# A change to a kernel

A Trainium2 kernel in raw Bass. Each change is traced through the code before it is run; then its result is given, and at the end why.

## The inputs

From the reference program:

~~~python
D_MODEL = 1024
BATCH = 1
SEQ = 512
DEPTH = 1
HGRN_KDIM = 128
HGRN_VDIM = 128
HGRN_HEADS = D_MODEL // HGRN_KDIM
HGRN_WIDTH = HGRN_HEADS * HGRN_KDIM
GLA_CHUNK = 64
SG_CHUNK = 128
SG_GROUP_CH = 128
SG_GROUPS = D_MODEL // SG_GROUP_CH
SG_WIDTH = SG_GROUPS * SG_GROUP_CH
IN_SPLITS = (HGRN_WIDTH, HGRN_WIDTH, HGRN_WIDTH, HGRN_WIDTH, HGRN_WIDTH,
             SG_WIDTH, SG_WIDTH, SG_WIDTH, D_MODEL, D_MODEL)
IN_WIDTH = 5 * HGRN_WIDTH + 3 * SG_WIDTH + 2 * D_MODEL
RMS_EPS = 1e-6
LN_EPS = 1e-5
LB_FLOOR = 1e-20
DEPTH_2 = 2
GRID_W = 64
CTX_LEN = 256
N_MIXERS = 2
BLK = 128
WINDOW = 128
ROPE_BASE = 10000.0
EPS = 1e-6
NEG_INF = -1e30
A_HEADS = 16
A_KV_HEADS = 4
A_GROUP = A_HEADS // A_KV_HEADS
A_HEAD_DIM = 64
A_WIDTH = A_HEADS * A_HEAD_DIM
A_KV_WIDTH = A_KV_HEADS * A_HEAD_DIM
A_IN = A_WIDTH + 2 * A_KV_WIDTH + A_WIDTH
B_HEADS = 16
B_NOPE = 64
B_ROPE = 32
B_V = 64
B_Q_RANK = 256
B_KV_RANK = 128
B_WIDTH = B_HEADS * B_V
_drawn_inputs = setup_inputs
def setup_inputs(seed=0):
    out = dict(first_inputs(seed))
    for name, value in second_inputs(seed + 1).items():
        if name != "x":
            out[name + "_2"] = value
    return out
def setup_inputs(seed=0):
    import zlib
    import numpy as np
    out = dict(_drawn_inputs(seed))
    spreads = {}
    factors = {'gnorm_w': 3.68,
     'ln_w': 5.623,
     'ln_b': 8.0,
     'b_s': 3.073,
     'norm_g_0_2': 8.0,
     'ada_b_0_2': 3.962,
     'a_sinks_0_2': 8.0,
     'norm_g_1_2': 8.0,
     'ada_b_1_2': 5.299,
     'b_q_norm_1_2': 8.0,
     'b_kv_norm_1_2': 8.0}
    for name, (base, spread) in spreads.items():
        noise = np.random.default_rng([zlib.crc32(name.encode()), seed]).standard_normal(out[name].shape)
        drawn = base * np.exp(spread * noise) if base else spread * noise
        out[name] = __import__('jax').numpy.asarray(drawn.astype(out[name].dtype))
    for name, factor in factors.items():
        out[name] = (out[name] * factor).astype(out[name].dtype)
    return out
~~~

## The kernel

This version passes the check below. Parts that the changes do not touch are left out, as marked.

~~~python
import concourse.bass as bass
from concourse import mybir
from contextlib import ExitStack
F32 = mybir.dt.float32
F32R = mybir.dt.float32r
U8 = mybir.dt.uint8
ACT = mybir.ActivationFunctionType
ALU = mybir.AluOpType
AX = mybir.AxisListType
P = 128
D = 1024
KT = D // P
S = 512
NT = S // P
C = 256
HEADS = 8
PAIRS = HEADS // 2
GCH = 8
STRIP = 256
# ... lines 20 to 24 left out
HEAD_STRIPS = ("q", "v", "ff", "ada", "ada", "fb", "i", "ada", "ada", "ga")
GATE_STRIPS = ("u|gb", "u|gb")
# ... lines 27 to 38 stand in the diff
B_QK = B_NOPE + B_ROPE
ALL = C + S
# ... lines 41 to 44 left out
class Phase:
    def __init__(self, before, iters, strips, counted=True):
        self.iters, self.strips = iters, strips
        self.split = [i for i, s in enumerate(strips) if s != "ada"]
        self.n0 = before.n0 + before.iters * len(before.strips) if before else 0
        self.k0 = before.k0 + before.iters * len(before.split) if before else 0
        self.a0 = before.a0 + before.iters * (len(before.strips) - len(before.split)) if before else 0
        self.per = 2 * len(self.split) if counted else 0
        self.t0 = before.t0 + before.iters * before.per if before else 0
        assert len(strips) % 2 == 0 and len(self.split) % 2 == 0
        self.last = before.strips[-2:] if before else ()
    def n(self, it, s):
        return len(self.strips) * it + (self.n0 + s)
    def k(self, it, s):
        return len(self.split) * it + (self.k0 + sum(i < s for i in self.split))
    def t(self, it, s):
        return self.per * it + (self.t0 + 2 * sum(i < s for i in self.split) * (self.per > 0))
    def w(self, s):
        return sum(i < s for i in self.split) % 2
    def j(self, s):
        return sum(i < s and i not in self.split for i in range(len(self.strips)))
# ... lines 66 to 71 stand in the diff
        place = {"at": (nc.sbuf_base + 63) // 64 * 64}
        def at(name, shape, dtype, offset):
            return nc.alloc_sbuf_tensor_at(name, shape, dtype, offset=offset)
        def region(nbytes):
            start = place["at"]
            place["at"] += (nbytes + 31) // 32 * 32
            assert place["at"] <= nc.sbuf_usable_end, place["at"] - nc.sbuf_usable_end
            return start
        KB = 1024
        r_raw, r_w = region(16 * KB), region(32 * KB)
        r_h, r_ya, r_yb = region(32 * KB), region(32 * KB), region(32 * KB)
        raw = at("raw", [P, 2, 2048], F32, r_raw)
# ... lines 84 to 95 left out
        a_diag = at("a_diag", [P, 2, NT, P], F32, r_ya + 16 * KB)
        a_128 = at("a_128", [P, 2, NT, P], F32, r_ya + 20 * KB)
# ... lines 98 to 104 stand in the diff
        f_b = at("f_b", [P, 2, S], F32, r_yb + 24 * KB)
        k_two = at("k_two", [P, 2, S], F32, r_yb + 24 * KB)
        k_sum = at("k_sum", [P, 2, S], F32, r_yb + 28 * KB)
        tot_a = at("tot_a", [P, 2, S], F32, r_yb + 28 * KB)
        r_vs = region(16 * KB)
        r_y = region(16 * KB)
        r_tmp = region(8 * KB)
        r_s = region(20 * KB)
# ... lines 113 to 199 left out
        kv_st = at("kv_st", [P, 3, NT + NC], F32, r_masks + 288)
        fw2 = at("fw2", [P, KT + 1], F32, r_masks + 384)
# ... lines 202 to 208 stand in the diff
        masks = at("masks", [P, 7, P], U8, r_masks)
        masks_f = at("masks_f", [P, 7, P], F32, r_ya)
        vec_rows = at("vec_rows", [P, P], F32, r_tmp)
        vec = at("vec", [P, P], F32, region(512))
# ... lines 213 to 218 left out
        VROWS = rows
        N_CONST = 16 * (3 + len(ROW))
# ... lines 221 to 231 stand in the diff
        c_sig = at("c_sig", [P, 2, KT], F32, region(64))
        r_gms = region(64)
        g_ms = at("g_ms", [P, 2, 2 * NT], F32, r_gms)
        x0_st = at("x0_st", [P, 3, NT], F32, r_gms)
# ... lines 236 to 243 stand in the diff
        v_stat = at("v_stat", [P, NT, 2], F32, r_mv)
        v_rstd = at("v_rstd", [P, NT], F32, r_mv + 32)
        ln_rows = at("ln_rows", [P, P], F32, r_tmp + 512)
        ln_cols = at("ln_cols", [P, 2 * GCH], F32, r_mv + 64)
        sink8 = at("sink8", [P, A_HEADS], F32, region(64))
        mods = at("mods", [P, 2, KT], F32, region(64))
        ps = ctx.enter_context(nc.psum_tensor("ps", [P, 8, S], F32))
        def sem(name):
            return ctx.enter_context(nc.semaphore(name))
        s_raw = [sem("s_raw0"), sem("s_raw1")]
        s_hi = sem("s_hi")
        s_lo = sem("s_lo")
        s_proj = sem("s_proj")
        s_ada = sem("s_ada")
        s_adasb = sem("s_adasb")
        s_adasum = sem("s_adasum")
        s_adaev = sem("s_adaev")
# ... lines 261 to 267 left out
        s_setup = sem("s_setup")
        s_lbx = sem("s_lbx")
        s_x = [sem(f"s_xin{n}") for n in range(NT)]
        s_aw = s_x[0:2]
# ... lines 272 to 301 left out
        s_wsum = sem("s_wsum")
        s_mix = sem("s_mix")
        s_yb = sem("s_yb")
# ... lines 305 to 404 left out
        w_in = t["w_in"][0, :, :].rearrange("(k p) n -> p k n", p=P)
        IN = {n: i * D for i, n in enumerate(
            ("q", "ff", "fb", "i", "ga", "u", "v", "gb", "ma", "mb"))}
        ada0 = t["ada_w_0_2"].rearrange("(k p) n -> p k n", p=P)
        ada1 = t["ada_w_1_2"].rearrange("(k p) n -> p k n", p=P)
# ... lines 410 to 417 stand in the diff
        a_kv = Phase(a_q, 1, ("k", "v"))
        a_g = Phase(a_kv, 2, ("g", "g"))
        a_out = Phase(a_g, 2, ("o", "o"))
        b_in = Phase(a_out, 1, ("cq", "kv"))
        b_g = Phase(b_in, 2, ("g", "g"))
        b_v = Phase(b_g, 1, ("v", "v"), counted=False)
# ... lines 424 to 429 stand in the diff
            return list(range(NC)) + (list(range(max(i - 1, NC), min(i + 2, NC + NT))) if i >= NC else [])
        QUADS = [(g, i) for g in range(A_KV) for i in range(NC + NT)]
        BLOCKS = [[(g, b) for b in quad_blocks(i)] for g, i in QUADS]
        FIRST = [sum(len(b) for b in BLOCKS[:x]) for x in range(A_QUADS + 1)]
# ... lines 434 to 441 left out
        def k_of(a, slot, n=STRIP):
            return a[:, slot, 0:KT * n].rearrange("p (k n) -> p k n", k=KT)
# ... lines 444 to 449 left out
        def _(sp):
            sp.dma_start(ident[:, :], t["ident"]).then_inc(s_const, 16)
            for n in range(NT):
                sp.dma_start(x_tok[:, n, :], t["x"][0, n * P:(n + 1) * P, :]).then_inc(s_x[n], 16)
            sp.dma_start(k_of(raw, 0), w_in[:, :, IN[HEAD_STRIPS[0]]:IN[HEAD_STRIPS[0]] + STRIP]).then_inc(s_raw[0], 32)
            for name in tuple(ROW)[5:]:
                sp.dma_start(vec_rows[ROW[name][0]:sum(ROW[name]), :], vector(name)).then_inc(s_const, 16)
# ... lines 457 to 479 stand in the diff
            sp.dma_start(bs_all[:, :, :].rearrange("p g t -> p (g t)"), t["b_s"].rearrange("o g t -> o (g t)").partition_broadcast(P)).then_inc(s_lnp, 16)
            for it in range(1, PAIRS):
                heads_it(it)
            for it in range(gates.iters):
# ... lines 484 to 487 left out
            def merge_it(it):
                c = it * STRIP
                for s, kind in enumerate(MERGE_STRIPS):
                    if kind in ("ma", "mb"):
                        src = w_in[:, :, bass.ds(c + IN[kind], STRIP)]
                    else:
                        src = (wpa if kind == "pa" else wpb)[:, :, bass.ds(c, STRIP)]
# ... lines 495 to 505 stand in the diff
            sp.dma_start(x_again[:, :, :], t["x"][0, :, :].rearrange("(n p) d -> p n d", p=P)).then_inc(s_x2, 16)
            for it in range(1, merge.iters):
                merge_it(it)
            for it in range(outs.iters):
                for s in range(2):
                    load(outs, it, s, [(k_of(raw, s % 2), w_out[:, :, (2 * it + s) * STRIP:(2 * it + s + 1) * STRIP])])
                    if not (it or s):
                        sp.wait_ge(s_proj, merge.t(merge.iters - 1, MERGE_STRIPS.index("pa")) + 2)
                        sp.dma_start(c_tok[:, :, :], t["ctx_2"][0, :, :].rearrange("(n p) d -> p n d", p=P)).then_inc(s_in2, 16)
            sp.wait_ge(s_xt, 2 * KT)
            sp.dma_start(cos_a[:, :], t["cos_a"]).then_inc(s_taba, 16)
            sp.dma_start(sin_a[:, :], t["sin_a"]).then_inc(s_taba, 16)
            sp.dma_start(sink8[:, :], t["a_sinks_0_2"].partition_broadcast(P)).then_inc(s_taba, 16)
# ... lines 519 to 527 left out
            sp.wait_ge(s_free, a_g.t0)
            sp.dma_start(mask_a[:, :], t["mask_a"]).then_inc(s_mska, 16)
# ... lines 530 to 532 left out
            for g in range(1, A_KV):
                if g == 2:
                    sp.wait_ge(s_asc, 4 * (NC + NT))
# ... lines 536 to 555 left out
            for m in range(B_HEADS // 2):
                if m >= 2:
                    sp.wait_ge(s_lo, b_up.k0 + m - 1)
                src = uq[:, :, 2 * m * B_QK:(2 * m + 2) * B_QK].rearrange("p k (h c) -> p k h c", h=2)
# ... lines 560 to 571 left out
        def _(act):
            def hi(ph, it, s, used=None, c=slice(0, 2 * D)):
# ... lines 574 to 579 left out
                nc.scalar.activation(w_hi[:, ph.w(s), c], raw[:, s % 2, c], ACT.Copy).then_inc(s_hi, 1)
            act.wait_ge(s_ones, 1)
            nc.scalar.activation(x0_st[:, 2, :], ones[:, 0:NT], ACT.Sqrt).then_inc(s_warm, 1)
            for n, name in enumerate(("ln_w", "ln_b")):
                act.dma_start(ln_rows[n * GCH:(n + 1) * GCH, :], t[name].rearrange("a b -> (a b)").rearrange("(k p) -> k p", p=P)).then_inc(s_const, 16)
            for name in tuple(ROW)[:5]:
                act.dma_start(vec_rows[ROW[name][0]:sum(ROW[name]), :], vector(name)).then_inc(s_const, 16)
            def hi_half(n):
                c = slice(n * D, (n + 1) * D)
                nc.scalar.activation(w_hi[:, 0, c], raw[:, 0, c], ACT.Copy).then_inc((s_hi0, s_hi)[n], 1)
# ... lines 590 to 597 left out
            for n in range(2, NT):
                nc.scalar.activation(x_tok[:, n, :], x_tok[:, n, :], ACT.Copy, scale=x0_st[:, 2, n:n + 1]).then_inc(s_xsa, 1)
# ... lines 600 to 603 left out
            for k in range(KT):
                act.wait_ge(s_xt, k + 1)
                nc.scalar.activation(h_hi[:, k, :], ps[:, k, :], ACT.Copy, scale=cols("norm_w")[:, k:k + 1]).then_inc(s_hh, 1)
            def set_up():
                act.wait_ge(s_wst, 1)
                nc.scalar.activation(wsT[:, :, :].rearrange("p g s -> p (g s)"), ps[:, 4:6, :].rearrange("p a s -> p (a s)"), ACT.Copy).then_inc(s_wst, 1)
                nc.scalar.activation(c_sig[:, :, :], c_raw, ACT.Sigmoid).then_inc(s_setup, 1)
# ... lines 611 to 622 stand in the diff
                    if kind == "ada":
                        continue
                    x = heads.split.index(s)
                    if x + 1 < NSPLIT_H:
                        hi(heads, it, heads.split[x + 1])
                    else:
                        hi(heads, it + 1, 0)
                    for j in range(2):
# ... lines 631 to 633 left out
                        act.wait_ge(s_proj, heads.t(it, s) + j + 1)
                        bank, a, b = ps[:, j, :], tmp[:, 2 * j, :], tmp[:, 2 * j + 1, :]
                        if kind != "i" and not (first and s == 0):
                            act.wait_ge(s_free, heads.t(it, s) + j - 1)
                        if kind == "v":
                            nc.scalar.activation(a, bank, ACT.Square).then_inc(s_sig, 1)
# ... lines 640 to 643 left out
                        elif kind in ("ff", "fb"):
                            nc.scalar.activation(a, bank, ACT.Sigmoid)
                            nc.scalar.activation(b, bank, ACT.Sigmoid, scale=-1.0).then_inc(s_sig, 1)
                        elif kind in ("q", "ga"):
# ... lines 648 to 660 stand in the diff
            def side_of(dst, src, b, side):
                d, x = [flat(a).rearrange("p (n a b) -> p n a b", a=2, b=b)[:, :, side, :] for a in (dst, src)]
                return nc.scalar.activation(d, x, ACT.Copy)
# ... lines 664 to 672 left out
            def gla_act(g, tt):
                if tt == 0:
                    act.wait_ge(s_ks, g + 1)
                    act.wait_ge(s_y, g + 1)
                    nc.scalar.activation(kb[:, :, :], kb_new[:, :, :], ACT.Copy).then_inc(s_kcopy, 1)
# ... lines 678 to 681 left out
                    nc.scalar.activation(a_diag[:, :, :, :].rearrange("p h n s -> p (h n s)"),
                                         ps[:, 2:4, :].rearrange("p a s -> p (a s)"), ACT.Copy).then_inc(s_gcp_act, 1)
                if tt == 7:
                    act.wait_ge(s_gla, 13 * g + 9)
                    nc.scalar.activation(a_128[:, :, :, :].rearrange("p h n s -> p (h n s)"),
                                         ps[:, 2:4, :].rearrange("p a s -> p (a s)"), ACT.Copy).then_inc(s_gcp_act, 1)
                if tt == 8:
                    act.wait_ge(s_gla, 13 * g + 10)
                    nc.scalar.activation(a_256[:, :, :, :].rearrange("p h n s -> p (h n s)"),
                                         ps[:, 2:6, :].rearrange("p a s -> p (a s)"), ACT.Copy).then_inc(s_gcp_act, 1)
# ... lines 692 to 707 left out
            for g in range(GCH):
                it, s = g // 2, g % 2
                for j in range(2):
# ... lines 711 to 729 left out
                    else:
                        act.wait_ge(s_free, gates.t(it, s))
# ... lines 732 to 735 left out
            def merge_act(it):
                for s, kind in enumerate(MERGE_STRIPS):
# ... lines 738 to 744 left out
                    if it == 0 and kind == "ma":
                        act.wait_ge(s_y, PAIRS + 1)
                        for k in range(KT):
                            nc.scalar.activation(ya_hi[:, k, :], y_a[:, k, :], ACT.Copy).then_inc(s_yah, 1)
                    if it == 0 and kind == "mb":
                        act.wait_ge(s_ybl, GCH)
                    for j in range(2):
                        if kind in ("ma", "mb"):
                            act.wait_ge(s_proj, merge.t(it, s) + j + 1)
# ... lines 754 to 762 stand in the diff
                for k in tiles:
                    act.wait_ge(s_m, k // 2 + 1)
                    nc.scalar.activation(h_hi[:, k, :], merged[:, k, :], ACT.Copy).then_inc(s_mh, 1)
            act.wait_ge(s_proj, merge.t(merge.iters - 1, merge.split[1]) + 2)
# ... lines 767 to 773 stand in the diff
                if k == 3:
                    merged_hi(KT - 2, KT - 1)
            hi(outs, 0, 1)
            hi(outs, 1, 0)
            for k in range(KT):
                act.wait_ge(s_ct, k + 1)
                nc.scalar.activation(xcT[:, k, :], ps[:, 6 + k % 2, 0:C], ACT.Copy).then_inc(s_ctx, 1)
# ... lines 781 to 786 left out
            def mod_hi(i, k, n, high, layer, o):
                shift = ada[:, 48 * layer + 2 * k + o:48 * layer + 2 * k + o + 1]
                src, scale = tmp[:, 2 + i % 2, 0:n], mods[:, o, k:k + 1]
# ... lines 790 to 794 left out
                nc.scalar.activation(high, src, ACT.Identity, scale=scale, bias=shift).then_inc(s_mhi, 1)
# ... lines 796 to 833 left out
            def a_stage(g, piece):
# ... lines 835 to 838 left out
                else:
                    half = piece - 1
# ... lines 841 to 1009 left out
            for n in range(NT):
                half = out_tok[:, n, 0:S]
                nc.scalar.activation(half, half, ACT.Copy, scale=f_inv[:, 2, n:n + 1]).then_inc(s_fe[0], 1)
        @block.gpsimd
        def _(pool):
# ... lines 1015 to 1064 left out
            def strips(*phases):
# ... lines 1066 to 1157 left out
        def _(dve):
# ... lines 1159 to 1201 left out
            def gla_double(g, l):
# ... lines 1203 to 1207 left out
                else:
                    src = tot_a if l % 2 == 0 else tot_b
# ... lines 1210 to 1230 left out
            def gla_keep(g, l):
                bank = 2 + 2 * (l % 2)
                v.copy_predicated(a_diag[:, :, :, :].rearrange("p h n s -> p (h n) s"),
                                  masks[:, l - 1, :].unsqueeze(1).to_broadcast([P, 2 * NT, P]),
                                  ps[:, bank:bank + 2, :].rearrange("p a (n s) -> p (a n) s", s=P)).then_inc(s_gcp_dve, 1)
# ... lines 1236 to 1240 left out
            def gla_out(g):
                dve.wait_ge(s_gla, 13 * g + 13)
                gate = y_a[:, bass.ds(2 * g, 2), :]
                v.scalar_tensor_tensor(kb[:, :, :], ps[:, 4:6, :], cols("gnorm_w"), gate, ALU.mult, ALU.mult).then_inc(s_gcp_dve, 1)
# ... lines 1245 to 1250 stand in the diff
                for x, s in enumerate(heads.split):
                    kind = HEAD_STRIPS[s]
                    for j in range(2):
                        tt = 2 * x + j
                        if not first:
# ... lines 1256 to 1268 left out
                        bank, a, b = ps[:, j, :], tmp[:, 2 * j, :], tmp[:, 2 * j + 1, :]
# ... lines 1270 to 1274 left out
                        elif kind == "ga":
                            sig += 1
                            dve.wait_ge(s_sig, sig)
                            v.tensor_tensor(y_a[:, bass.ds(2 * it + j, 1), :], bank, a, ALU.mult).then_inc(s_free, 1)
                        elif kind == "v":
# ... lines 1280 to 1283 left out
                            v.tensor_tensor(b, b, bank, ALU.mult).then_inc(s_pre, 1)
                            sig += 1
                            dve.wait_ge(s_sig, sig)
                            v.tensor_tensor(vs[:, 2 * j:2 * j + 2, bass.ds(it * STRIP, STRIP)],
                                            bank.rearrange("p (n c) -> p n c", c=STRIP),
                                            a.rearrange("p (n c) -> p n c", c=STRIP), ALU.mult).then_inc(s_free, 1)
                            dve.wait_ge(s_free, heads.t(it, s) + j + 1)
                            for n in range(2 * j, 2 * j + 2):
                                v.bn_stats(v_bn[:, n, bass.ds(6 * it, 6)], vs[:, n, bass.ds(it * STRIP, STRIP)])
                        elif kind == "i":
                            dve.wait_ge(s_proj, heads.t(it, s) + j + 1)
                            v.tensor_copy(v_tok[:, 2 * j:2 * j + 2, :],
                                          bank.rearrange("p (n c) -> p n c", c=STRIP)).then_inc(s_free, 1)
                        else:
                            sig += 1
                            d, f, k = (0, f_f, kf_new) if kind == "ff" else (1, f_b, kb_new)
                            dve.wait_ge(s_sig, sig)
# ... lines 1301 to 1306 stand in the diff
                        dve.wait_ge(s_free, heads.t(it, s) + 2)
                        v.tensor_tensor(k_sum[:, :, :], kf_new[:, :, :], kb_new[:, :, :], ALU.add).then_inc(s_ks, 1)
                assert isinstance(sig, int) is False or sig == 12 * it + 12, sig
# ... lines 1310 to 1326 left out
            def combine(g):
# ... lines 1328 to 1333 left out
                dve.wait_ge(s_free, gates.t0 + 2 * g + 2)
                v.tensor_tensor(tmp[:, 3, :], tmp[:, 3, :], u_g[:, :], ALU.mult).then_inc(s_yb, 1)
# ... lines 1336 to 1346 left out
            def offsets():
                dve.wait_ge(s_lnp, 16)
                dve.wait_ge(s_wsum, 2)
# ... lines 1350 to 1353 left out
            dve.wait_ge(s_free, gates.t0)
            for g in range(GCH):
                for j in range(2):
# ... lines 1357 to 1363 left out
                    if j == 0:
# ... lines 1365 to 1372 left out
                        if g:
                            dve.wait_ge(s_yb, g)
                        v.tensor_tensor(u_g[:, :], tmp[:, 0, :], ps[:, 0, :], ALU.mult).then_inc(s_free, 1)
                    else:
                        dve.wait_ge(s_sigg, 3 * g + 3)
                        link(v.tensor_tensor(tmp[:, 2, :], tmp[:, 2, :], ps[:, 1, :], ALU.mult))
# ... lines 1379 to 1401 stand in the diff
                        col = bass.ds(2 * it + j, 1)
                        if x < 2:
                            dve.wait_ge(s_sigm, 4 * it + 2 * x + j + 1)
                            dve.wait_ge(s_free, merge.t(it, s) + j)
                            dve.sem_inc(s_free, 1)
                        elif x == 2:
                            dve.wait_ge(s_proj, merge.t(it, s) + j + 1)
                            v.tensor_tensor(merged[:, col, :], ps[:, j, :], tmp[:, j, :], ALU.mult).then_inc(s_free, 1)
                        else:
                            dve.wait_ge(s_proj, merge.t(it, s) + j + 1)
# ... lines 1412 to 1414 left out
                            if j:
# ... lines 1416 to 1422 stand in the diff
            def residual(tiles):
# ... lines 1424 to 1517 left out
            for it in range(a_q.iters):
                for s in range(2):
                    for j in range(2):
# ... lines 1521 to 1523 left out
                        src = ps[:, 4, j * C:(j + 1) * C] if m in (2, 3) else ps[:, 2 * j + 1, 0:C]
# ... lines 1525 to 1535 left out
            for j in range(2):
                dve.wait_ge(s_proj, a_kv.t(0, 1) + j + 1)
                dst = va[:, NC:NC + NT, :] if j == 0 else va[:, 0:NC, :]
                src = ps[:, 2 * j:2 * j + (2, 1)[j], :].rearrange("p a s -> p (a s)").rearrange("p (n c) -> p n c", c=STRIP)
# ... lines 1540 to 1557 left out
            def a_max(x, h):
# ... lines 1559 to 1564 left out
                src = ps[:, 2 * (u % 2):2 * (u % 2) + 2, :].rearrange("p a s -> p (a s)")[:, 0:n]
# ... lines 1566 to 1584 left out
            def a_done(x):
# ... lines 1586 to 1589 left out
                bank = ps[:, 6 + x % 2, :].rearrange("p (a m q) -> p a m q", a=2, m=2)
# ... lines 1591 to 1714 left out
            def b_max(x, u):
# ... lines 1716 to 1719 left out
                src = ps[:, 2 * (n % 2):2 * (n % 2) + 2, :].rearrange("p a s -> p (a s)")[:, 0:ALL]
# ... lines 1721 to 1764 left out
        def _(pe):
# ... lines 1766 to 1796 left out
            def weight_sums():
                pe.wait_ge(s_wst, 2)
                for a in range(2):
                    last = mm(ps[:, 4 + a, :], ones[:, :], wsT[:, 4 * a:4 * a + 4, :].rearrange("p g s -> p (g s)"), start=True, stop=True)
                last.then_inc(s_wsum, 1)
# ... lines 1802 to 1824 left out
            def ada_strip(ph, it, s, bank):
                a = ph.a(it, s)
                pe.wait_ge(s_raw[s % 2], 16 * ph.n(it, s) + 32 - 16 * (s % 2))
# ... lines 1828 to 1843 stand in the diff
                    pe.wait_ge(s_ks, g + 1)
                    pe.wait_ge(s_y, g + 1)
# ... lines 1846 to 1904 left out
            def head_tiles(it, first):
                for s, kind in enumerate(HEAD_STRIPS):
                    if kind == "ada":
                        continue
                    for j in range(2):
                        tt = 2 * heads.split.index(s) + j
                        if first and tt == 0:
                            first_tile()
                            turn_weights()
                        else:
                            project(heads, it, s, j, kind in ("v", "i"))
                        if not first:
# ... lines 1917 to 1928 stand in the diff
                head_tiles(it, False)
            def mix(g):
# ... lines 1931 to 1937 stand in the diff
                    last = mm(ps[:, 7, n * P:(n + 1) * P], vs[:, n, g * P:(g + 1) * P], wsT[:, g, :], start=True, stop=True)
                last.then_inc(s_mix, 1)
            for g in range(GCH):
# ... lines 1941 to 1951 left out
            for it in range(0, merge.iters):
                for s, kind in enumerate(MERGE_STRIPS):
                    if kind == "ada":
                        continue
                    for j in range(2):
                        x_hi, x_lo = {"pa": (ya_hi, ya_lo), "pb": (yb_hi, yb_lo)}.get(kind, (h_hi, h_lo))
# ... lines 1958 to 1972 stand in the diff
                    pe.wait_ge(s_xe, k - 3)
# ... lines 1974 to 1976 left out
            def spread(bank, c, roots):
                for n, r in enumerate(roots):
# ... lines 1979 to 1985 left out
            pe.wait_ge(s_adaev, 24)
# ... lines 1987 to 2032 left out
            def half(j, n=P):
# ... lines 2034 to 2306 left out
            def f_turn(k):
# ... lines 2308 to 2310 left out
                for n in range(NT):
                    bank = 2 + n if k < NT else (6, 7, 2, 3)[n]
# ... lines 2313 to 2338 left out
    def rotary(dim, heads, ahead=0):
# ... lines 2340 to 2370 left out
~~~

## The check

Each version is built for the chip and then run in the instruction-level simulator with its race detector on. The run must end, and the outputs must be finite and agree with the reference within bounds. A version can fail by a data race, a semaphore race, a deadlock, NaN or inf, wrong values, a read of memory that it has not written, or a refusal by the build. The simulator fills memory that was never written with NaN and refuses most reads of bytes that still belong to an earlier tile. The race detector takes semaphore waits and drains, with what follows from them, as order. Queue order serves between TensorE's matmuls and transposes, except in the row-tile case below; on another engine it does not order a compute instruction's write after an earlier compute instruction's read, whatever the distance. It also counts as data races, when nothing orders them, two engines on one PSUM bank and 32-partition quadrant, reads included; two matmuls from different row tiles of one tiling mode into one bank and quadrant; and two Pool instructions in which different Q7 cores both read or both write the same 16 partitions, the cores being counted from each operand's start partition. A wait on an engine's compute instruction covers its earlier compute instructions. Most reads of SBUF or PSUM bytes last written under another tensor's name are refused, padding included.

## Change 1, to the kernel above

~~~diff
--- before.py
+++ after.py
@@ -27,12 +27,14 @@
 MERGE_STRIPS = ("ma", "mb", "pa", "pb")
 GATE_SLOT = (0, 1, None, 2, 3, None, 4, 5, None, 6, 7, None, 8, 9, 10, 11)
 HEAD_ADA, HEAD_SUM = {(1, 1): 3, (2, 0): 4, (5, 0): 7, (6, 0): 8}, {(2, 0): 3, (2, 1): 4, (5, 1): 7, (6, 1): 8}
-MERGE_ADA = {(0, 6): (0, 0), (0, 7): (0, 1), (1, 1): (1, 0), (1, 2): (1, 1), (1, 3): (2, 0), (1, 4): (2, 1), (1, 5): (3, 0),
-             (1, 6): (3, 1), (2, 1): (4, 0), (2, 2): (4, 1), (2, 3): (5, 0), (2, 4): (5, 1), (2, 5): (6, 0), (2, 6): (6, 1),
-             (3, 1): (7, 0), (3, 2): (7, 1)}
-MERGE_SUM = {(1, 1): 0, (1, 4): 1, (1, 6): 2, (2, 0): 3, (2, 4): 4, (2, 6): 5, (3, 0): 6, (3, 4): 7}
-MERGE_LOAD = {(1, 0): 0, (1, 1): 1, (1, 2): 2, (2, 0): 3, (2, 1): 4, (2, 2): 5, (3, 0): 6, (3, 1): 7}
-N_ADA = 8
+N_FIRST, N_HEAD, N_ADA = 5, 17, 24
+FIRST_ADA = {2: (0,), 3: (1,), 4: (2,), 5: (3,), 6: (4,), 7: (5,), 8: (6,), 9: (7,), 10: (8, 9)}
+FIRST_SUM = {(0, 5): 0, (0, 7): 1, (0, 9): 2, (0, 10): 3, (1, 0): 4}
+FIRST_LOAD = {(0, 2): (0, 1), (0, 6): (2, 3), (0, 9): (4, 5), (1, 0): (6, 7), (1, 1): (8, 9)}
+MERGE_ADA = {(0, 6): 34, (0, 7): 35, (1, 1): 36, (1, 2): 37, (1, 3): 38, (1, 4): 39, (1, 5): 40, (1, 6): 41, (2, 1): 42,
+             (2, 2): 43, (2, 3): 44, (2, 4): 45, (2, 5): 46, (2, 6): 47}
+MERGE_SUM = {(1, 1): 17, (1, 4): 18, (1, 6): 19, (2, 0): 20, (2, 4): 21, (2, 6): 22, (3, 0): 23}
+MERGE_LOAD = {(1, 0): 17, (1, 1): 18, (1, 2): 19, (2, 0): 20, (2, 1): 21, (2, 2): 22, (3, 0): 23}
 OUT_STRIPS = ("o", "o")
 A_HEADS, A_KV, A_HD, A_GROUP = 16, 4, 64, 4
 B_HEADS, B_NOPE, B_ROPE, B_V, B_QR, B_KVR = 16, 64, 32, 64, 256, 128
@@ -66,6 +68,11 @@
     def a(self, it, s):
         m = len(self.strips) - len(self.split)
         return m * it + (self.a0 + sum(i < s and i not in self.split for i in range(len(self.strips))))
+class Heads(Phase):
+    def n(self, it, s):
+        return self.split.index(s) if it == 0 else len(self.split) + len(self.strips) * (it - 1) + s
+    def a(self, it, s):
+        return N_FIRST + 4 * (it - 1) + self.j(s)
 def block_kernel(nc, t):
     ctx = ExitStack()
     with ctx:
@@ -98,7 +105,6 @@
         a_256 = at("a_256", [P, 2, NT, 2 * P], F32, r_ya + 24 * KB)
         q_new = at("q_new", [P, 2, S], F32, r_yb)
         kf_new = at("kf_new", [P, 2, S], F32, r_yb + 4 * KB)
-        v_bn = at("v_bn", [P, NT, 6 * PAIRS], F32, r_yb + 8 * KB)
         ws_sum = at("ws_sum", [P, GCH, P], F32, r_yb + 12 * KB)
         kb_new = at("kb_new", [P, 2, S], F32, r_yb + 16 * KB)
         f_f = at("f_f", [P, 2, S], F32, r_yb + 20 * KB)
@@ -202,7 +208,6 @@
         out_tok = at("out_tok", [P, NT, D], F32, r_yb)
         f_g = at("f_g", [P, KT, S], F32, r_s)
         f_sum = at("f_sum", [P, S], F32, r_tmp + 4 * KB)
-        f_inv = at("f_inv", [P, 3, NT], F32, region(64))
         x_again = at("x_again", [P, NT, D], F32, r_s)
         x1T = xT
         ones = at("ones", [P, P], F32, region(512))
@@ -221,11 +226,11 @@
         def cols(name):
             a, n = ROW[name]
             return vec[:, a:a + n]
-        lb_raw = at("lb_raw", [P, 2, HEADS], F32, region(64))
-        lb_exp = at("lb_exp", [P, 2, HEADS], F32, region(64))
-        lb_sum = at("lb_sum", [P, 2, HEADS], F32, region(64))
-        lb_soft = at("lb_soft", [P, 2, HEADS], F32, region(64))
-        lb = at("lb", [P, 2, HEADS], F32, region(64))
+        r_lb = region(384)
+        lb_raw, lb_exp, lb_sum, lb_soft, lb = [at(n, [P, 2, HEADS], F32, r_lb + 64 * i) for i, n in enumerate(
+            ("lb_raw", "lb_exp", "lb_sum", "lb_soft", "lb"))]
+        v_bn = at("v_bn", [P, NT, 6 * PAIRS], F32, r_lb)
+        f_inv = at("f_inv", [P, 3, NT], F32, r_lb + 320)
         lb_floor = at("lb_floor", [P, 2, HEADS], F32, region(64))
         lb_rest = at("lb_rest", [P, 2, HEADS], F32, region(64))
         ada = at("ada", [P, 96], F32, region(384))
@@ -236,8 +241,9 @@
         c_raw = cols("c_2").tensor[:, ROW["c_2"][0]:ROW["c_2"][0] + 16].rearrange("p (o k) -> p o k", o=2)
         cT = at("cT", [P, 2 * KT + 32], F32, region(192))
         ada_sb = [at(f"ada_sb{n}", [P, STRIP], F32, b) for n, b in enumerate((r_s + 10 * KB,))]
-        ada_w = at("ada_w", [P, 2, 2048], F32, r_y)
-        ada_acc = at("ada_acc", [P, 2, STRIP], F32, r_s + 16 * KB)
+        ada_half_w = [at(f"ada_half{n}", [P, KT // 2, STRIP], F32, b) for n, b in enumerate((r_s + 4 * KB, r_yb + 8 * KB))]
+        ada_strip_w = at("ada_strip", [P, 2, 2048], F32, r_y)
+        ada_acc = [at(f"ada_acc{n}", [P, 2, STRIP], F32, r_s + b * KB) for n, b in enumerate((10, 16))]
         def ada_mid(ph, it, s):
             return ada_sb[0]
         pick2 = at("pick2", [P, 2], F32, region(32))
@@ -410,8 +416,9 @@
         wpa = t["w_proj_a"][0, :, :].rearrange("(k p) n -> p k n", p=P)
         wpb = t["w_proj_b"][0, :, :].rearrange("(k p) n -> p k n", p=P)
         w_out = t["w_out"][0, :, :].rearrange("(k p) n -> p k n", p=P)
-        heads = Phase(None, PAIRS, HEAD_STRIPS)
+        heads = Heads(None, PAIRS, HEAD_STRIPS)
         gates = Phase(heads, GCH // 2, GATE_STRIPS)
+        gates.n0, gates.a0 = heads.n(PAIRS, 0), N_HEAD
         merge = Phase(gates, KT // 2, MERGE_STRIPS)
         outs = Phase(merge, KT // 4, OUT_STRIPS)
         a_q = Phase(outs, 2, ("q", "q"))
@@ -424,6 +431,8 @@
         b_up = Phase(b_v, B_HEADS // 4, ("up", "up"), counted=False)
         b_out = Phase(b_up, 2, ("o", "o"))
         b_out.n0 -= B_HEADS // 2
+        def ada_count(n):
+            return 16 * min(n + 1, N_FIRST) + max(0, min(n + 1, N_HEAD) - N_FIRST) + 16 * max(0, n + 1 - N_HEAD)
         def flat(x):
             return x[:, :, :].rearrange("p h s -> p (h s)")
         def quad_blocks(i):
@@ -457,23 +466,28 @@
             def load(ph, it, s, src):
                 n = ph.n(it, s)
                 if s >= 2 or ph.last or not (isinstance(it, int) and it == 0):
-                    kinds = (tuple(ph.strips[s - 2:s]) if s >= 2 else
-                             tuple(ph.strips[-2:] if not (isinstance(it, int) and it == 0) else ph.last)[s:] + tuple(ph.strips[:s]))
-                    splits = sum(k != "ada" for k in kinds)
-                    if kinds[0] == "ada":
-                        sp.wait_ge(s_ada, ph.a(it, s) - (2 - splits) + 1)
+                    kinds = ph.strips[s - 2:s] if s >= 2 else ((ph.strips if it else ph.last)[-2:] + ph.strips)[s:s + 2]
+                    splits = 2 if ph is heads and (it == 0 or it == 1 and s < 2) else sum(k != "ada" for k in kinds)
+                    if splits < 2 and kinds[0] == "ada":
+                        sp.wait_ge(s_ada, ada_count(ph.a(it, s) - (2 - splits)))
                     else:
                         sp.wait_ge(s_lo, ph.k(it, s) - splits + 1)
                 for dst, part in src:
                     sp.dma_start(dst, part).then_inc(s_raw[s % 2], 16 * (2 // len(src)))
+            def ada_cols(n):
+                return (ada0 if n < 12 else ada1)[:, :, n % 12 * STRIP:(n % 12 + 1) * STRIP]
             def heads_it(it, s0=0):
                 for s, kind in list(enumerate(HEAD_STRIPS))[s0:]:
                     if kind == "ada":
-                        n = heads.a(it, s)
-                        src = (ada0 if n < 12 else ada1)[:, :, n % 12 * STRIP:(n % 12 + 1) * STRIP]
-                    else:
-                        src = w_in[:, :, it * STRIP + IN[kind]:(it + 1) * STRIP + IN[kind]]
-                    load(heads, it, s, [(k_of(raw, s % 2), src)])
+                        if it:
+                            load(heads, it, s, [(k_of(raw, s % 2), ada_cols(heads.a(it, s)))])
+                        continue
+                    load(heads, it, s, [(k_of(raw, s % 2), w_in[:, :, it * STRIP + IN[kind]:(it + 1) * STRIP + IN[kind]])])
+                    for i in FIRST_LOAD.get((it, s), ()):
+                        h = i % 2
+                        if i >= 2:
+                            sp.wait_ge(s_ada, 8 * (i - 1))
+                        sp.dma_start(ada_half_w[h][:, :, :], ada_cols(i // 2)[:, h * KT // 2:(h + 1) * KT // 2, :]).then_inc(s_aw[h], 16)
             sp.dma_start(wsT[:, :, :], t["w_s"][0, :, :, :].rearrange("g t s -> t g s")).then_inc(s_ws, 16)
             sp.dma_start(masks_f[:, :, :], t["masks"].rearrange("l p s -> p l s")).then_inc(s_mskf, 16)
             heads_it(0, 1)
@@ -495,11 +509,11 @@
                     load(merge, it, s, [(k_of(raw, s % 2), src)])
                     if (it, s) in MERGE_LOAD:
                         n = MERGE_LOAD[it, s]
-                        if n == 0:
+                        if n == N_HEAD:
                             sp.wait_ge(s_yal, KT)
-                        if n >= 2:
-                            sp.wait_ge(s_ada, merge.a0 + 16 * (n - 1))
-                        sp.dma_start(k_of(ada_w, n % 2), ada1[:, :, (4 + n) * STRIP:(5 + n) * STRIP]).then_inc(s_aw[n % 2], 16)
+                        if n >= N_HEAD + 2:
+                            sp.wait_ge(s_ada, ada_count(n - 2))
+                        sp.dma_start(k_of(ada_strip_w, n % 2), ada_cols(n)).then_inc(s_aw[n % 2], 16)
             merge_it(0)
             sp.wait_ge(s_yb, GCH)
             sp.wait_ge(s_mix, GCH)
@@ -611,12 +625,11 @@
                 act.wait_ge(s_lbx, 1)
                 nc.scalar.activation(lb_exp[:, :, :], lb_raw[:, :, :], ACT.Exp).then_inc(s_lbx, 1)
             def ada_part(ph, it, s, bank):
-                act.wait_ge(s_ada, ph.a(it, s) + 1)
+                act.wait_ge(s_ada, ada_count(ph.a(it, s)))
                 nc.scalar.activation(ada_mid(ph, it, s)[:, :], ps[:, bank, 0:STRIP], ACT.Copy).then_inc(s_adasb, 1)
-            def ada_out(ph, it, s, bank):
-                act.wait_ge(s_adasum, ph.a(it, s) + 1)
-                nc.scalar.activation(ada[:, bass.ds(4 * ph.a(it, s), 4)], ps[:, bank, STRIP:STRIP + 4],
-                                     ACT.Copy).then_inc(s_adaev, 1)
+            def ada_out(n, bank):
+                act.wait_ge(s_adasum, n + 1)
+                nc.scalar.activation(ada[:, 4 * n:4 * n + 4], ps[:, bank, STRIP:STRIP + 4], ACT.Copy).then_inc(s_adaev, 1)
             def head_tiles(it, first):
                 sig = 13 * it
                 for s, kind in enumerate(HEAD_STRIPS):
@@ -648,13 +661,15 @@
                             nc.scalar.activation(a, bank, ACT.Sigmoid).then_inc(s_sig, 1)
                         if not first and kind != "v":
                             gla_keys(it - 1, tt)
-                        if (s, j) in HEAD_SUM:
-                            ada_out(heads, it, HEAD_SUM[s, j], 6 + heads.j(HEAD_SUM[s, j]) % 2)
-                        if (s, j) in HEAD_ADA:
-                            if first and s == 1:
-                                act.wait_ge(s_wsum, 1)
-                                nc.scalar.activation(ws_sum[:, :, :].rearrange("p g s -> p (g s)"), ps[:, 4:6, :].rearrange("p a s -> p (a s)"),
-                                                     ACT.Copy).then_inc(s_wsum, 1)
+                        if (it, tt) in FIRST_SUM:
+                            ada_out(FIRST_SUM[it, tt], 7)
+                        if first and tt == 3:
+                            act.wait_ge(s_wsum, 1)
+                            nc.scalar.activation(ws_sum[:, :, :].rearrange("p g s -> p (g s)"), ps[:, 4:6, :].rearrange("p a s -> p (a s)"),
+                                                 ACT.Copy).then_inc(s_wsum, 1)
+                        if not first and (s, j) in HEAD_SUM:
+                            ada_out(heads.a(it, HEAD_SUM[s, j]), 6 + heads.j(HEAD_SUM[s, j]) % 2)
+                        if not first and (s, j) in HEAD_ADA:
                             ada_part(heads, it, HEAD_ADA[s, j], 6 + heads.j(HEAD_ADA[s, j]) % 2)
                     if first and s == 0:
                         set_up()
@@ -754,9 +769,7 @@
                             act.wait_ge(s_free, merge.t(it, s) + j - 1)
                             nc.scalar.activation(tmp[:, 2 * x + j, :], ps[:, j, :], ACT.Sigmoid).then_inc(s_sigm, 1)
                         if (it, 2 * s + j) in MERGE_SUM:
-                            a = merge.a0 + MERGE_SUM[it, 2 * s + j]
-                            act.wait_ge(s_adasum, a + 1)
-                            nc.scalar.activation(ada[:, 4 * a:4 * a + 4], ps[:, 7, STRIP:STRIP + 4], ACT.Copy).then_inc(s_adaev, 1)
+                            ada_out(MERGE_SUM[it, 2 * s + j], 7)
             for it in range(0, merge.iters):
                 merge_act(it)
             def merged_hi(*tiles):
@@ -767,7 +780,7 @@
             merged_hi(*range(KT - 2))
             hi(outs, 0, 0)
             act.wait_ge(s_yal, KT)
-            act.wait_ge(s_ada, merge.a0 + 16 * N_ADA)
+            act.wait_ge(s_ada, ada_count(N_ADA - 1))
             for k in range(KT):
                 act.wait_ge(s_xt, KT + k + 1)
                 nc.scalar.activation(xT[:, k, :], ps[:, 2 + k % 4, :], ACT.Copy).then_inc(s_xe, 1)
@@ -1245,6 +1258,31 @@
                 dve.wait_ge(s_gcp_dve, 9 * g + 9)
                 v.tensor_tensor(gate, ps[:, 2:4, :], kb[:, :, :], ALU.mult).then_inc(s_y, 1)
                 dve.wait_ge(s_y, g + 2)
+            def ada_half(i):
+                n, half = i // 2, i % 2
+                if n < N_FIRST:
+                    dve.wait_ge(s_aw[half], 16 * (n + 2))
+                    w, acc = ada_half_w[half], ada_acc[0]
+                else:
+                    dve.wait_ge(s_aw[n % 2], 16 * (N_FIRST + (n - N_HEAD) // 2 + 2))
+                    w, acc = k_of(ada_strip_w, n % 2)[:, half * KT // 2:(half + 1) * KT // 2, :], ada_acc[1]
+                if i == 0:
+                    dve.wait_ge(s_setup, 2)
+                if i == 2 * N_HEAD:
+                    dve.wait_ge(s_adaev, n)
+                for x in range(KT // 2):
+                    k = half * KT // 2 + x
+                    if k == KT - 1 and n:
+                        dve.wait_ge(s_adasum, n)
+                    for o in range(2):
+                        part, c = ps[:, 6, o * STRIP:(o + 1) * STRIP], cT[:, 2 * k + o:2 * k + o + 1]
+                        if n or k:
+                            dve.wait_ge(s_ada, ada_count(n) - 16 + 2 * k + o - 1)
+                        if k == 0:
+                            v.tensor_scalar(part, w[:, x, :], c, None, ALU.mult).then_inc(s_ada, 1)
+                        else:
+                            v.scalar_tensor_tensor(part if k < KT - 1 else acc[:, o, :], w[:, x, :], c, part,
+                                                   ALU.mult, ALU.add).then_inc(s_ada, 1)
             def head_tiles(it, first):
                 g = it - 1
                 sig = 12 * it
@@ -1301,6 +1339,9 @@
                             col = bass.ds(2 * it + j, 1)
                             v.tensor_scalar(f[:, j, :], a, lb_rest[:, d, col], lb_floor[:, d, col], ALU.mult, ALU.add)
                             v.tensor_scalar(k[:, j, :], b, lb_rest[:, d, col], None, ALU.mult).then_inc(s_free, 1)
+                        if first:
+                            for i in FIRST_ADA.get(tt, ()):
+                                ada_half(i)
                     if first and s == 0:
                         set_up()
                     if kind == "fb":
@@ -1379,23 +1420,6 @@
                         v.tensor_tensor(u_g[:, :], u_g[:, :], tmp[:, 2, :], ALU.mult).then_inc(s_free, 1)
             combine(GCH - 1)
             base_m = chain["n"]
-            def ada_half(n, half):
-                dve.wait_ge(s_aw[n % 2], 16 * (n // 2 + 2))
-                if n == 0 and half == 0:
-                    dve.wait_ge(s_adaev, merge.a0)
-                w = k_of(ada_w, n % 2)
-                for k in range(half * KT // 2, (half + 1) * KT // 2):
-                    if k == KT - 1 and n:
-                        dve.wait_ge(s_adasum, merge.a0 + n)
-                    for o in range(2):
-                        part, c = ps[:, 6, o * STRIP:(o + 1) * STRIP], cT[:, 2 * k + o:2 * k + o + 1]
-                        if n or k:
-                            dve.wait_ge(s_ada, merge.a0 + 16 * n + 2 * k + o - 1)
-                        if k == 0:
-                            v.tensor_scalar(part, w[:, k, :], c, None, ALU.mult).then_inc(s_ada, 1)
-                        else:
-                            v.scalar_tensor_tensor(part if k < KT - 1 else ada_acc[:, o, :], w[:, k, :], c, part,
-                                                   ALU.mult, ALU.add).then_inc(s_ada, 1)
             def merge_dve(it):
                 for x, s in enumerate(merge.split):
                     for j in range(2):
@@ -1416,7 +1440,7 @@
                                 dve.wait_ge(s_free, merge.t(it, s) + 2)
                                 dve.sem_inc(s_m, 1)
                         if (it, 2 * x + j) in MERGE_ADA:
-                            ada_half(*MERGE_ADA[it, 2 * x + j])
+                            ada_half(MERGE_ADA[it, 2 * x + j])
             for it in range(0, merge.iters):
                 merge_dve(it)
             chain["n"] = base_m + 2 * merge.iters
@@ -1828,16 +1852,29 @@
                 free = a - 1 if ph is heads else a
                 if free > 0:
                     pe.wait_ge(s_adaev, free)
+                if a == N_FIRST:
+                    pe.wait_ge(s_ada, ada_count(a - 1))
                 w = k_of(raw, s % 2)
                 for k in range(KT):
                     q = k % 4 * 32
                     last = mm(ps[q:q + 32, bank, 0:STRIP], cT[:, 2 * k:2 * k + 32], w[:, k, :], start=(k < 4), stop=(k >= 4))
                 last.then_inc(s_ada, 1)
             def ada_sum(ph, it, s, bank):
-                pe.wait_ge(s_adasb, ph.a(it, s) + 1)
+                pe.wait_ge(s_adasb, ph.a(it, s) - N_FIRST + 1)
                 for m in range(2):
                     last = mm(ps[:, bank, STRIP + 2 * m:STRIP + 2 * m + 2], ada_mid(ph, it, s)[:, m * P:(m + 1) * P], pick2[:, :],
                               start=True, stop=True)
+                last.then_inc(s_adasum, 1)
+            def part_sum(n):
+                pe.wait_ge(s_ada, ada_count(n))
+                if n:
+                    pe.wait_ge(s_adaev, n)
+                if n == N_HEAD:
+                    pe.wait_ge(s_yb, GCH)
+                for m in range(2):
+                    for o in range(2):
+                        c = STRIP + 2 * m + o
+                        last = mm(ps[:, 7, c:c + 1], ada_acc[n >= N_HEAD][:, o, m * P:(m + 1) * P], ones[:, 0:1], start=True, stop=True)
                 last.then_inc(s_adasum, 1)
             def gla(g, step):
                 if step == 0:
@@ -1917,12 +1954,14 @@
                             if tt == 0:
                                 gla(it - 1, 0)
                             gla(it - 1, tt + 1)
-                        if (s, j) in HEAD_SUM:
+                        if (it, tt) in FIRST_SUM:
+                            part_sum(FIRST_SUM[it, tt])
+                        if first and tt == 3:
+                            weight_sums()
+                            pe.wait_ge(s_setup, 3)
+                        if not first and (s, j) in HEAD_SUM:
                             ada_sum(heads, it, HEAD_SUM[s, j], 6 + heads.j(HEAD_SUM[s, j]) % 2)
-                        if (s, j) in HEAD_ADA:
-                            if first and s == 1:
-                                weight_sums()
-                                pe.wait_ge(s_setup, 3)
+                        if not first and (s, j) in HEAD_ADA:
                             ada_strip(heads, it, HEAD_ADA[s, j], 6 + heads.j(HEAD_ADA[s, j]) % 2)
             head_tiles(0, True)
             for it in range(1, PAIRS):
@@ -1931,7 +1970,7 @@
                 if g == 0:
                     pe.wait_ge(s_vs, NT)
                     pe.wait_ge(s_wst, 2)
-                    pe.wait_ge(s_adaev, gates.a0)
+                    pe.wait_ge(s_adaev, N_HEAD)
                 else:
                     pe.wait_ge(s_yb, g)
                 for n in range(NT):
@@ -1958,15 +1997,7 @@
                         low = {"pa": (s_yal, 0), "pb": (s_ybl, 0)}.get(kind)
                         project(merge, it, s, j, False, x_hi, x_lo, ready=None if it or j else low)
                         if (it, 2 * s + j) in MERGE_SUM:
-                            n = MERGE_SUM[it, 2 * s + j]
-                            pe.wait_ge(s_ada, merge.a0 + 16 * (n + 1))
-                            pe.wait_ge(s_yb, GCH)
-                            pe.wait_ge(s_adaev, merge.a0 + n)
-                            for m in range(2):
-                                for o in range(2):
-                                    c = STRIP + 2 * m + o
-                                    last = mm(ps[:, 7, c:c + 1], ada_acc[:, o, m * P:(m + 1) * P], ones[:, 0:1], start=True, stop=True)
-                            last.then_inc(s_adasum, 1)
+                            part_sum(MERGE_SUM[it, 2 * s + j])
             pe.wait_ge(s_x2, 16)
             for k in range(KT):
                 if k >= 4:
~~~

### Trace

1. The hunks in order.
 - Tables: 24 ada strips now split as 0–4 (DVE, first head trip), 5–16 (PE, trips 1–3) and 17–23 (DVE, merge).
 - `Heads`: new `n` and `a`.
 - `v_bn` leaves `r_yb + 8 KB`. `v_bn`, the five `lb*` tensors and `f_inv` share `r_lb`, 384 B.
 - New `ada_half_w` at `r_s + 4 KB` and `r_yb + 8 KB`, 4 KB each. `ada_acc` gets a second place at `r_s + 10 KB`.
 - `gates.n0`, `gates.a0` and `ada_count` are set.
 - SP: `load` waits, half-strip loads on `s_aw`, merge loads.
 - ACT: `ada_out`, the `FIRST_SUM` places and the final `s_ada` wait.
 - DVE: `ada_half` moves earlier and is called in trip 0.
 - PE: `part_sum` in bank 7, and a new wait in `ada_strip`.

2. Space. Six regions of 64 B become one of 384. `v_bn` is 4·24·4 = 384 B; `f_inv` is 48 B at +320, ending at 368. Nothing grows.

3. Does `v_bn` overwrite live `lb` bytes? Its first `bn_stats` is in the `v` strip, after `if first and s == 0: set_up()`. Ahead of it stands `dve.wait_ge(s_free, heads.t(it, s) + j + 1)`, on a DVE instruction issued after `set_up`, so DVE's own reads of `lb` are covered. ACT's read of `lb_raw` raises `s_lbx`; the DVE line consuming it is left out, but `lb_exp` has to be awaited to be used. The four trips write all 24 columns of each `n`.

4. Raw slots. Trip 0 uses s = 0, 1, 2, 5, 6, 9 with n = 0..5, so n and s agree in parity and `16*n + 32 - 16*(s%2)` holds. Trip 1 starts at 6. `gates.n0` = 6 + 30 = 36, set before `merge` is constructed.

5. `load` waits in trip 0: s=2 needs `s_lo` ≥ 1, s=5 ≥ 2, s=6 ≥ 3, s=9 ≥ 4; each is the previous holder of that slot. Trip 1: s=0 needs 5 (`i`), s=1 needs 6 (`ga`). For s=5, a is 7 and `ada_count(5)` = 81, which is strip 3. For s=9, `ada_count(7)` = 83, strip 7. Trip 2, s=0: `ada_count(8)` = 84, strip 8. Gates, s=0: `ada_count(16)` = 92. All match the holders.

6. Half-strip buffers. Half i waits for `s_ada` ≥ 8(i−1): i=2 needs 8, i=9 needs 64. Each half issues four k by two o, eight increments, so i−2 is fully read. `s_aw[h]` starts at 16 from `x_tok`; strip n waits for 16(n+2), so 32 for n=0 and 96 for n=4. In merge n=17 uses `s_aw[1]` at 112, n=18 `s_aw[0]` at 112, n=19 `s_aw[1]` at 128. These agree.

7. Is `s_aw` safe so early, being `s_x[0:2]`? Halves 0 and 1 are issued after `s_lo` ≥ 1. A reader waiting for `s_x[0]` ≥ 16 could in principle meet the second DMA's increments if nothing ordered it first. The readers of `s_x` and the writer of the first `s_lo` are in lines left out; no finding rests on this.

8. DVE self-order in bank 6. n=0: k=0 needs no wait; k=1, o=0 waits 1 and o=1 waits 2. n=1, k=0 waits 15, then 16. n=17: `ada_count(17)` = 108, less 16 is 92, so 91 and then 92, plus `s_adaev` ≥ 17. Each wait covers the previous instruction on that half bank. Operands are legal: one tensor input from PSUM, FP32 output. `cT` is guarded by `s_setup` ≥ 2; which instruction makes the second increment is left out.

9. Banks. In trip 0 DVE owns bank 6; PE writes and ACT reads bank 7. The x transposes used both, but `h_hi` feeds the first projections, which precede tile 2. At trip 1, strip a=5 in bank 6 waits `ada_count(4)` = 80, the last DVE write there. Strip a=6 in bank 7 waits `s_adaev` ≥ 5, ACT's last read. No pair is left unordered.

10. `ada_acc[0]` and `ada_sb[0]` overlap at `r_s + 10 KB`. ACT writes `ada_sb` first at trip 1, (1,1); its `ada_out(4)` at tile 0 waited `s_adasum` ≥ 5, after PE's last read. Within trip 0, DVE's k=7 waits `s_adasum` ≥ n before rewriting the accumulator. The overlap closes there.

11. Can the new waits form a cycle? `part_sum(0)` at PE tile 5 needs `s_ada` 16, from DVE tiles 2 and 3. DVE tile 5 (half 3) needs `s_adasum` 1, from PE after the tile 5 projection, whose bank was freed at DVE tile 3. Last: DVE tile 10 (half 9) needs `s_adasum` 4 from PE tile 10, which needs `s_ada` 64 (DVE tile 9) and `s_adaev` 3 (ACT tile 9). SP at (0,6) waits 16 from tiles 2–3, whose `v` strip is already loaded; at (1,1) it waits 64 from tile 9, whose halves were issued at (1,0). No cycle appears.

12. Merge sums: 17 at (1,1) follows halves 34 and 35 at (0,6) and (0,7); 20 at (2,0) follows (1,5) and (1,6); 23 at (3,0) follows (2,5) and (2,6). ACT's final wait is `ada_count(23)` = 80 + 12 + 112 = 204. `s_adaev` totals 5 + 12 + 7 = 24, PE's constant. `s_adasb` now counts from strip 5, and `ada_sum` subtracts `N_FIRST`.

13. Do the half buffers hit other tensors? At `r_yb + 8 KB` the neighbours are `kf_new` (4–8 KB) and `ws_sum` (12–16 KB); moving `v_bn` empties 8–12 KB. At `r_s + 4 KB` some of the other owners are left out. ACT may enter trip 1 tile 0 on `s_free` ≥ 11, which does not cover halves 8 and 9, so a tensor it wrote there would race. The printed lines show none.

14. Weighing. Counts, slots and circular waits close. The riskiest visible new access is DVE's trip 0 use of bank 6 against the PE strip of trip 1, closed by `pe.wait_ge(s_ada, ada_count(a - 1))`. What remains is the partly unseen layout of `r_s` and the early reuse of `s_x`; if it fails, a data race or a semaphore race is likeliest. The forecast is a pass.

Verdict before the run: it passes the check (chance of passing: 62 in 100).

### Result

The version passed the check. It also gave the right result on a Trainium2 chip.

## Why change 1 passed

A near version failed with a data race:

~~~text
RaceCondition: Single-core race (core 0)
WRITE(raw_49) without proper synchronization with prior op WRITE(raw_49) that updates s_raw0 to 576, but this WRITE only waited on s_raw0 >= 544. Both are SDMA packets (numbered per (queue, engine) ring, over the whole run, in the order their producers registered them): prior is packets on HWDGE queue of SP (qSPDynamicHW) engines 0,1,2,3,4,5,6,7,8,9,10,11,12,13,14,15 (#60 on engine 0); current is packets on HWDGE queue of SP (qSPDynamicHW) engines 0,1,2,3,4,5,6,7,8,9,10,11,12,13,14,15 (#62 on engine 0): same ring (engine 0), but no packet from #60 up to (not including) #62 carries DMB or WB, a [cut]
[cut]
~~~

From that version to this one:

~~~diff
--- before.py
+++ after.py
@@ -419,5 +419,5 @@
         heads = Heads(None, PAIRS, HEAD_STRIPS)
         gates = Phase(heads, GCH // 2, GATE_STRIPS)
-        gates.n0 = heads.n(PAIRS, 0)
+        gates.n0, gates.a0 = heads.n(PAIRS, 0), N_HEAD
         merge = Phase(gates, KT // 2, MERGE_STRIPS)
         outs = Phase(merge, KT // 4, OUT_STRIPS)
~~~

The fragile place is the raw slot handover from the last head trip to the gates. The first gate load refills slot 0, held by head strip `s` = 8 of trip 3, whose `a` is 5 + 4·2 + 3 = 16. For `gates`, `kinds` is ("ada", "ga"), so `splits` is 1 and SP runs `sp.wait_ge(s_ada, ada_count(ph.a(it, s) - (2 - splits)))`. With `gates.a0` = `N_HEAD` = 17 that is `ada_count(16)` = 92, the increment of PE's strip 16. PE had itself waited for that load, so both the read and the earlier write are ordered first.

The near version set only `gates.n0`. The inherited `Phase` formula gives 4·(10 − 6) = 16, because it counts four ada strips in every trip, while the new scheme has five strips before trip 1. The wait became `ada_count(15)` = 91, one strip short.

The message agrees: `s_raw0` reaches 576 with n = 34, since 16·34 + 32 = 576, and n = 34 is strip 8 of trip 3. The 544 it had waited for is n = 32, strip 6. The deciding rule, that a rewrite needs a wait covering the previous DMA into those bytes, is the message's, and the Trainium skill's DMA page says the same: when a later descriptor in one queue of one SDMA engine completes, an earlier one is sure to have finished reading but not writing.

The trace in hindsight. Step 5 decided it: "Gates, s=0: `ada_count(16)` = 92" is exactly the wait the near version missed, and its "All match the holders" is right. Step 4 recounted `gates.n0` = 36 but passed over `gates.a0`; step 5 used its value without saying what the inherited 16 would do. One detail of step 9 is false: the increment to 80 is not the last DVE write in bank 6, since at `k` = 7 DVE reads `part` there and writes `ada_acc[0]`; the wait still covers DVE's last access, so the step's conclusion stands.

Steps 3, 7, 8 and 13 rested partly on left-out lines: the DVE wait on `s_lbx`, the `s_x` readers, the second `s_setup` increment and some of the other owners at `r_s + 4 KB`. The pass settles those for the simulator, including the doubt about early use of `s_aw`; the right result on the chip is a separate run.

To carry over. When a change overrides the counting of one phase, recompute every base that the next phase inherits from the old formula, and evaluate its first load's wait against the strip that last held that slot.
